# Trunk of FFN, attention with RWKV, and gated recurrence layers

A Trainium2 kernel in Tile, and a series of changes to it. Each change is traced through the code, then its result is given.

The kernel keeps the activations transposed in eight `x` tiles of 128 features by 512 tokens and runs the phases `0A12C3`: feed-forward layers, a mixed attention and RWKV layer, and a gated recurrence. `weights` loads each matrix into a `raw` tile and splits it into hi and lo F32R parts; `mm3` then adds three matmuls per block in PSUM. The mixed layer projects its inputs in `IN_ORDER`, inverts triangular blocks in `base_inverse` and `inverse_levels`, and runs the remaining steps in the sequence of `ORDER`. TensorE does the products, while VectorE, ScalarE and GpSimd do the elementwise work and DMAs carry weights and DRAM spills. Tile derives all waits from the tile accesses, and tiles of one tag share its slots in the order of their first writes.

## The inputs

The reference program's inputs, by name, type and shape:

~~~text
x: float32 [1, 512, 1024]
norm_ffn: float32 [2, 2, 1024]
ffn_w_gate: float32 [2, 2, 1024, 2816]
ffn_w_up: float32 [2, 2, 1024, 2816]
ffn_w_down: float32 [2, 2, 2816, 1024]
norm_mix: float32 [2, 1024]
ab_w_in: float32 [1, 1024, 3328]
ab_w_out: float32 [1, 1024, 1024]
att_rel_bias: float32 [1, 8, 257]
rwkv_mu: float32 [1, 1792]
rwkv_w0: float32 [1, 512]
rwkv_w_up: float32 [1, 64, 512]
rwkv_a0: float32 [1, 512]
rwkv_a_up: float32 [1, 64, 512]
rwkv_g_up: float32 [1, 128, 512]
rwkv_k_k: float32 [1, 512]
rwkv_k_a: float32 [1, 512]
rwkv_r_k: float32 [1, 8, 64]
rwkv_ln_w: float32 [1, 512]
rwkv_ln_b: float32 [1, 512]
rwkv_v0: float32 [0, 512]
rwkv_v_down: float32 [0, 512, 32]
rwkv_v_up: float32 [0, 32, 512]
c_w_in: float32 [1, 1024, 2560]
c_conv_w: float32 [1, 4, 1280]
c_conv_b: float32 [1, 1280]
c_wa: float32 [1, 10, 128, 128]
c_ba: float32 [1, 1280]
c_wx: float32 [1, 10, 128, 128]
c_bx: float32 [1, 1280]
c_lambda: float32 [1, 1280]
c_w_out: float32 [1, 1280, 1024]
norm_final: float32 [1024]
~~~

## The kernel

This version passes the check below. Parts that the changes do not touch are left out, as marked.

~~~python
from contextlib import ExitStack
import numpy as np
import concourse.bass as bass
import concourse.tile as tile
from concourse import mybir
from concourse.masks import make_identity
from concourse._compat import with_exitstack
F32 = mybir.dt.float32
F32R = mybir.dt.float32r
BF16 = mybir.dt.bfloat16
U32 = mybir.dt.uint32
AF = mybir.ActivationFunctionType
ALU = mybir.AluOpType
AX = mybir.AxisListType
PSUM = bass.MemoryType.PSUM
DRAM = bass.MemoryType.DRAM
P = 128
D = 1024
NT = 512
KD = D // P
DFF = 2816
NF = DFF // P
DR = 1280
NR = DR // P
EPS = 1e-6
PRIO = 200
ORDER = "P0 T0 S0 P1 R0 U0 L2 L1 X0 O0 W0 T1 M0 S1 N0 U1 R1 O1 R2 X1 W1 M1 P2 T2 P3 N1 T3 S2 R3 L3 O2 U2 X2 U3 W2 F M2 X3 N2 S3 O3 W3 M3 N3"
IN_ORDER = "D0 D1 K0 D2 V0 N0 M0 R0 K1 N1 D3 V1 M1 G0 R1 K2 N2 G1 K3 V2 M2 N3 M3 R2 R3 V3 G2 G3"
PRE = "Q0 Q1 Q2 B0 L0 Q3"
WARM = 8
FIRST = 256
DECAY = 0.606531
GN_EPS = 64e-5
DOWN_CHUNKS = ((0, 8), (8, 7), (15, 7))
VEC = {}
# ... lines 36 to 43 left out
NVEC = _at
class Trunk:
    def __init__(self, ctx, tc, ins, out, first):
        self.ctx, self.tc, self.nc, self.ins, self.out = ctx, tc, tc.nc, ins, out
        nc = self.nc
        pool = lambda name, bufs, **k: ctx.enter_context(tc.tile_pool(name=name, bufs=bufs, **k))
        self.cp = pool("const", 1)
        self.wp = pool("weights", 2)
        self.bp = pool("big", 3)
        self.xp = pool("x", 8)
        self.dp = pool("dram", 1, space=DRAM)
        self.mmp = pool("mm", 4, space=PSUM)
        self.auxp = pool("aux", 4, space=PSUM)
        self.n = 0
        warm = self.cp.tile([P, NT], F32, tag="sq", name="warm", bufs=2)
        nc.vector.memset(warm, 1.0)
        warm = warm.bitcast(BF16)[:, :NT]
        ps = self.aux_ps("warm")
        for _ in range(WARM):
            nc.tensor.matmul(ps, warm[:, 0:P], warm, start=True, stop=True)
        self.ahead = [
            self.wp.tile([P, 1024], F32, tag="raw", name=self.uid("raw"), bufs=4) for _ in first
        ]
        self.early = len(first)
        self.x = [self.xp.tile([P, NT], F32, tag="x", name=f"x{k}") for k in range(KD)]
        self.vec = self.cp.tile([P, NVEC], F32, name="vec")
        nc.scalar.dma_start(out=self.vec, in_=ins["vec"])
        self.ones = self.cp.tile([P, P], F32, name="ones")
        nc.gpsimd.memset(self.ones, 1.0)
        self.ones_r = self.cp.tile([P, P], F32R, name="ones_r")
        nc.vector.tensor_copy(self.ones_r, self.ones)
        self.ident = self.cp.tile([P, P], F32, name="ident")
        make_identity(nc, self.ident)
        self.eps = self.cp.tile([P, 1], F32, name="eps")
        nc.gpsimd.memset(self.eps, EPS)
        nc.scalar.activation(self.cp.tile([P, 1], F32, name="table"), self.eps, AF.Copy)
        for k in range(KD):
            nc.sync.dma_start(out=self.x[k], in_=ins["xT"][k])
            if k < 2 * len(first):
                i, c = k % len(first), slice(FIRST, D) if k >= len(first) else slice(0, FIRST)
                nc.sync.dma_start(out=self.ahead[i][:, c], in_=first[i][:, c])
    def uid(self, s):
        self.n += 1
        return f"{s}_{self.n}"
    def v(self, name, i=0, n=1):
        c = VEC[name] + i
        return self.vec[:, c : c + n]
    def mm_ps(self, what="mm"):
        return self.mmp.tile([P, NT], F32, tag="mm", name=self.uid(what))
    def aux_ps(self, what="aux"):
        return self.auxp.tile([P, NT], F32, tag="aux", name=self.uid(what))
    def split(self, hi, lo, src, lo_eng=None):
        nc = self.nc
        nc.scalar.activation(hi, src, AF.Copy)
        (lo_eng or nc.vector).tensor_tensor(lo, src, hi.bitcast(F32), ALU.subtract)
    def load(self, src, cols):
        raw = self.wp.tile([P, 1024], F32, tag="raw", name=self.uid("raw"), bufs=4)
        self.nc.sync.dma_start(out=raw[:, :cols], in_=src)
        return raw
    def weights(self, src, cols, lo_eng=None, at=None):
        nc = self.nc
        raw = self.ahead.pop(0) if self.ahead else self.load(src, cols)
        cuts = [0, FIRST, cols] if self.early else [0, cols]
        self.early = max(self.early - 1, 0)
        hi, lo = at or [
            self.wp.tile([P, 1024], F32R, tag=t, name=self.uid(t), bufs=2) for t in ("whi", "wlo")
        ]
        with self.tc.high_priority(offset=PRIO):
            for a, b in zip(cuts, cuts[1:]):
                self.split(hi[:, a:b], lo[:, a:b], raw[:, a:b], lo_eng)
        return hi, lo
    def mm3(self, ps, ah, al, bh, bl, start, stop):
        mm = self.nc.tensor.matmul
        mm(ps, ah, bh, start=start, stop=False)
        mm(ps, ah, bl, start=False, stop=False)
        mm(ps, al, bh, start=False, stop=stop)
    def norm_begin(self, gain):
        self.last = gain == VEC["norm_final"]
        if not self.last:
            self.xh = self.bp.tile([P, KD, NT], F32R, tag="big", name=self.uid("xh"))
            self.xl = self.bp.tile([P, KD, NT], F32R, tag="big", name=self.uid("xl"))
        self.gain = gain
        self.ss = self.cp.tile([P, NT], F32, tag="ss", name=self.uid("ss"))
    def norm_split(self, k):
        nc = self.nc
        x, g = self.x[k], self.vec[:, self.gain + k : self.gain + k + 1]
        nc.scalar.activation(self.xh[:, k], x, AF.Copy, scale=g)
        nc.vector.scalar_tensor_tensor(
            self.xl[:, k], x, g, self.xh[:, k].bitcast(F32), ALU.mult, ALU.subtract
        )
    def norm_square(self, k, first=False):
        nc = self.nc
        sq = self.cp.tile([P, NT], F32, tag="sq", name=self.uid("sq"), bufs=2) if k else self.ss
        if first:
            nc.gpsimd.tensor_tensor(sq, self.x[k], self.x[k], ALU.mult)
        else:
            nc.scalar.activation(sq, self.x[k], AF.Square)
        if k:
            eng = nc.gpsimd if k < KD - 1 and not first else nc.vector
            eng.tensor_tensor(self.ss, self.ss, sq, ALU.add)
    def norm_tile(self, k):
        if not self.last:
            self.norm_split(k)
        self.norm_square(k)
    def rsqrt(self, out, src, scale, bias):
        nc = self.nc
        nc.scalar.activation(out, src, AF.Sqrt, scale=scale, bias=bias)
        nc.vector.reciprocal(out, out)
    def norm_end(self):
        nc = self.nc
        ps = self.aux_ps("rms")
        parts = [self.cp.tile([P, NT], F32R, tag="sq", name=self.uid("ssp"), bufs=2) for _ in range(2)]
        self.split(*parts, self.ss)
        for i in range(2):
            nc.tensor.matmul(ps, self.ones_r, parts[i], start=i == 0, stop=i == 1)
        self.rs = self.cp.tile([P, NT], F32, tag="rs", name=self.uid("rs"))
        self.rsqrt(self.rs, ps, 1.0 / D, self.eps)
    def ffn(self, li, next_gain):
# ... lines 162 to 164 left out
        with tc.tile_pool(name=f"ffn{li}", bufs=1, reuse_waits="tile") as fp:
            hbig = self.bp.tile([P, 8, NT], F32R, tag="big", name=self.uid("hbig"))
            hh, hl = [], []
            for f in range(NF):
# ... lines 169 to 171 left out
                else:
                    hh.append(fp.tile([P, NT], F32R, name=f"hh{li}_{f}"))
                    hl.append(fp.tile([P, NT], F32R, name=f"hl{li}_{f}"))
            for f in range(NF):
                pss = [self.mm_ps("gu") for _ in range(2)]
                both, at = [(0,), (1,)], None
                if self.early:
                    both, at = [(0, 1)], hbig.rearrange("p (a b) n -> p a (b n)", b=2)[:, 2:4]
                for ss in both:
                    parts = []
                    for s in ss:
                        place = at if s == 0 else None
                        parts.append(self.weights(wgu[li, f, s], D, at=None if place is None else (at[:, 0], at[:, 1])))
                    for k in range(KD):
                        c = slice(k * P, (k + 1) * P)
                        for s, (wh, wl) in zip(ss, parts):
                            self.mm3(
                                pss[s], wh[:, c], wl[:, c], xh[:, k], xl[:, k], k == 0, k == KD - 1
                            )
                g = fp.tile([P, NT], F32, tag="g", name=self.uid("g"), bufs=2)
                nc.vector.tensor_tensor(g, pss[0], rs, ALU.mult)
                s = fp.tile([P, NT], F32, tag="s", name=self.uid("s"), bufs=2)
                nc.scalar.activation(s, g, AF.Silu)
                nc.gpsimd.tensor_tensor(s, s, rs, ALU.mult)
                h = fp.tile([P, NT], F32, tag="h", name=self.uid("h"), bufs=2)
                nc.vector.tensor_tensor(h, pss[1], s, ALU.mult)
                self.split(hh[f], hl[f], h)
            self.norm_begin(next_gain)
            if self.last:
                self.final_begin(fp)
            for m in range(KD - 1 if self.last else KD):
                ps = self.mm_ps("down")
                for f0, nf in DOWN_CHUNKS:
                    wh, wl = self.weights(wd[li, m, :, f0 * P : (f0 + nf) * P], nf * P)
                    for j in range(nf):
                        f = f0 + j
                        c = slice(j * P, (j + 1) * P)
                        self.mm3(ps, wh[:, c], wl[:, c], hh[f], hl[f], f == 0, f == NF - 1)
                x = self.x[m]
                nc.vector.scalar_tensor_tensor(x, ps, 0.5, x, ALU.mult, ALU.add)
                self.norm_tile(m)
                if self.last:
                    self.final_tile(m)
            if self.last:
                self.final_end(fp, wd[li, KD - 1], hh, hl)
            else:
                self.norm_end()
    def proj(self, src, xh, xl, lo_eng=None):
        wh, wl = self.weights(src, D, lo_eng)
        ps = self.mm_ps("proj")
        for k in range(KD):
            c = slice(k * P, (k + 1) * P)
            self.mm3(ps, wh[:, c], wl[:, c], xh[:, k], xl[:, k], k == 0, k == KD - 1)
        return ps
    def ab(self, next_gain):
        nc, tc = self.nc, self.tc
        xd = self.dp.tile([KD, P, NT], F32, name="xd")
        for k in range(KD):
            nc.sync.dma_start(out=xd[k], in_=self.x[k])
        self.gd = self.dp.tile([4, P, NT], F32, name="gd")
        self.rkvd = self.dp.tile([4, P, NT], F32, name="rkvd")
        ps = self.aux_ps("rst")
        for j in range(4):
            c = slice(j * P, (j + 1) * P)
            nc.tensor.matmul(ps[:, j : j + 1], self.ss[:, c], self.ones[:, 0:1], start=True, stop=True)
        self.rst = self.cp.tile([P, 4], F32, name="rst")
        self.rsqrt(self.rst, ps[:, 0:4], 1.0 / D, self.eps)
        with tc.tile_pool(name="ab", bufs=1, reuse_waits="tile") as rp:
            self.ab_consts(rp)
            self.mt = self.bp.tile([P, 32, P], F32, tag="big", name="mt")
            nc.gpsimd.memset(self.mt, 0.0)
            with tc.tile_pool(name="ab_in", bufs=1, reuse_waits="tile") as ep:
                self.lora(ep)
                self.dec, self.kv, self.kk, self.vv, self.rr, self.pairs = ({} for _ in range(6))
                step = {
                    "D": lambda p: self.rwkv_decay(p, rp, ep),
                    "K": lambda p: self.pair_k(p, ep),
# ... lines 249 to 253 left out
                }
                for o in IN_ORDER.split():
                    step[o[0]](int(o[1]))
            with ExitStack() as st:
                scope = lambda n: st.enter_context(tc.tile_pool(name=n, bufs=1, reuse_waits="tile"))
                tp = self.biasp = scope("ab_tri")
                self.xu = tp.tile([P, 32, P], F32, name="xu")
                self.xlo = tp.tile([P, 32, 64], F32, name="xlo")
                nc.gpsimd.memset(self.xu, 0.0)
                nc.gpsimd.memset(self.xlo, 0.0)
                self.z = tp.tile([P, 256], F32, name="z")
                self.z2 = tp.tile([P, NT], F32, name="z2")
                self.qkd = self.dp.tile([4, 2, 2, P, NT], F32, name="qkd")
                self.v_proj(rp)
                with tc.tile_pool(name="ab_inv", bufs=1, reuse_waits="tile") as ip:
# ... lines 269 to 272 left out
                self.tok = self.bp.tile([P, 8, NT], F32, tag="big", name="tok")
                self.probs = self.bp.tile([P, 2, 4, 4, P], F32, tag="big", name="probs")
                self.oa, self.ob = [], []
                self.ak, self.parts, self.rks, self.wkv = {}, {}, {}, {}
                step = {
                    "P": self.key_products,
                    "T": self.chunk_tokens,
# ... lines 280 to 287 left out
                    "O": lambda p: self.att_out(p, rp),
                }
                for o in ORDER.split():
                    if o == "F":
                        self.ahead.append(self.load(self.ins["wout"][0, 0], D))
                    else:
                        step[o[0]](int(o[1]))
                oa, ob = self.oa, self.ob
                self.x = []
                place = self.bp.tile([P, 4, 2 * NT], F32R, tag="big", name="wout_parts")
                self.out_part(0, oa, place, xd)
                self.norm_begin(next_gain)
                self.out_part(1, ob)
                self.norm_end()
    def ab_consts(self, rp):
        nc = self.nc
        self.blk = rp.tile([P, P], F32, name="blk")
        nc.gpsimd.memset(self.blk, 0.0)
        for h in range(2):
            nc.gpsimd.memset(self.blk[64 * h : 64 * h + 64, 64 * h : 64 * h + 64], 1.0)
        self.blk_r = rp.tile([P, P], F32R, name="blk_r")
        nc.vector.tensor_copy(self.blk_r, self.blk)
        self.ident2 = rp.tile([P, 64], F32, name="ident2")
        nc.vector.tensor_copy(self.ident2, self.ident[:, 0:64])
        nc.vector.tensor_copy(self.ident2[64:128], self.ident[64:128, 64:128])
        self.mask = rp.tile([P, 2, P], F32, name="mask")
        nc.gpsimd.memset(self.mask, 1.0)
        for i in range(2):
            nc.gpsimd.affine_select(
                out=self.mask[:, i], in_=self.mask[:, i], pattern=[[1, P]],
                compare_op=ALU.is_ge, fill=0.0, base=i - 1, channel_multiplier=-1,
            )
        self.gneps = rp.tile([P, 1], F32, name="gneps")
        nc.gpsimd.memset(self.gneps, GN_EPS)
        self.omu = rp.tile([P, 14], F32, name="omu")
        nc.vector.tensor_scalar(self.omu, self.v("mu", 0, 14), -1.0, 1.0, ALU.mult, ALU.add)
        self.dcs = rp.tile([P, 4, 3], F32, name="dcs")
    def shifted(self, m, ep, tag):
        nc = self.nc
        ps = self.proj(self.ins["rw"][m], self.xh, self.xl, self.nc.gpsimd)
        t = ep.tile([P, NT], F32, tag="pt", name=self.uid("pt"), bufs=2)
        nc.vector.tensor_tensor(t, ps, self.rs, ALU.mult)
        o = ep.tile([P, NT], F32, tag=tag, name=self.uid(tag), bufs=2 if m < 12 else 1)
        nc.scalar.activation(o, t, AF.Copy, scale=self.omu[:, m : m + 1])
        nc.vector.scalar_tensor_tensor(
            o[:, 1:], t[:, : NT - 1], self.v("mu", m), o[:, 1:], ALU.mult, ALU.add
        )
        return o
    def lora(self, ep):
        nc = self.nc
        self.up = ep.tile([P, 2, NT], F32, name="lora_up")
        nc.sync.dma_start(out=self.up, in_=self.ins["lora"])
        self.reset = ep.tile([P, 4, P + 1], F32, name="reset")
        nc.gpsimd.memset(self.reset, 1.0)
        nc.gpsimd.memset(self.reset[:, :, 0:1], 0.0)
        self.wa = self.shifted(12, ep, "lora_wa")
        nc.scalar.activation(self.wa[0:64], self.wa[0:64], AF.Tanh)
        self.gg = self.shifted(13, ep, "lora_g")
        nc.scalar.activation(self.gg, self.gg, AF.Sigmoid)
    def rwkv_decay(self, p, rp, ep):
# ... lines 348 to 350 left out
        keep = lambda s: rp.tile([P, NT], F32, tag="pp", name=f"{s}{p}", bufs=22)
# ... lines 352 to 354 left out
        e = ep.tile([P, 4, P + 1], F32, tag="e", name=self.uid("e"), bufs=4)
# ... lines 356 to 359 left out
        a = ep.tile([P, NT], F32, name=f"a{p}")
# ... lines 361 to 363 left out
        g = ep.tile([P, NT], F32, tag="g", name=self.uid("g"))
# ... lines 365 to 370 left out
        mid = ep.tile([P, 4, 1], F32, tag="mid", name=self.uid("mid"))
# ... lines 372 to 382 left out
    def pair_k(self, p, ep):
        nc = self.nc
        self.kv[p] = k = self.shifted(4 + p, ep, "k")
        self.kk[p] = kk = ep.tile([P, NT], F32, tag="kk", name=self.uid("kk"))
        nc.scalar.activation(kk, k, AF.Square, scale=self.v("k_k", p))
    def pair_norm(self, p):
        nc = self.nc
        kkt, rt, kh, kah, a = self.dec[p]
        k, kk = self.kv[p], self.kk[p]
        ps = self.aux_ps("kkn")
        nc.tensor.matmul(ps, self.blk, kk, start=True, stop=True)
        nc.vector.tensor_scalar(kk, ps, 1e-24, None, ALU.max)
        self.rsqrt(kk, kk, 1.0, 0.0)
        nc.vector.scalar_tensor_tensor(kk, k, self.v("k_k", p), kk, ALU.mult, ALU.mult)
        nc.vector.tensor_tensor(kkt, kk, kkt, ALU.mult)
        nc.vector.scalar_tensor_tensor(kah, kk, -1.0, kah, ALU.mult, ALU.mult)
    def pair_lmat(self, p):
        nc = self.nc
        kkt, rt, kh, kah, k2 = self.dec[p]
        self.products(self.mt[:, 8 * p : 8 * p + 8], kah, kkt, 0)
        nc.vector.scalar_tensor_tensor(k2, k2, 1.0, self.kv[p], ALU.add, ALU.mult)
        nc.gpsimd.tensor_tensor(kh, k2, kh, ALU.mult)
    def pair_v(self, p, rp, ep):
        nc = self.nc
        self.vv[p] = v = self.shifted(8 + p, ep, "vv")
        ps = self.aux_ps("vtr")
        for j in range(4):
            nc.tensor.transpose(ps[:, j * P : (j + 1) * P], v[:, j * P : (j + 1) * P], self.ident)
        vt = rp.tile([P, NT], F32, tag="pp", name=f"vt{p}", bufs=22)
        nc.scalar.activation(vt, ps, AF.Copy)
        self.pairs[p] = (*self.dec[p][:4], vt)
    def pair_r(self, p, ep):
        nc = self.nc
        _, rt, _, _, k2 = self.dec[p]
        self.rr[p] = r = self.shifted(p, ep, "r")
        nc.gpsimd.tensor_tensor(rt, r, rt, ALU.mult)
        nc.vector.scalar_tensor_tensor(r, r, self.v("r_k", p), k2, ALU.mult, ALU.mult)
    def pair_bonus(self, p):
        nc = self.nc
        v, ps = self.vv[p], self.aux_ps("rk_sum")
        nc.tensor.matmul(ps, self.blk, self.rr[p], start=True, stop=True)
        nc.vector.tensor_tensor(v, ps, v, ALU.mult)
        nc.sync.dma_start(out=self.rkvd[p], in_=v)
    def v_proj(self, rp):
        nc = self.nc
        vps = [self.mm_ps("vproj") for _ in range(4)]
        for i in range(4):
            wh, wl = self.weights(self.ins["av"][i], D, nc.gpsimd)
            for kk in range(2):
                k = 2 * i + kk
                c = slice(kk * NT, (kk + 1) * NT)
                for j in range(4):
                    t = slice(j * P, (j + 1) * P)
                    xh, xl = self.xh[:, k, t], self.xl[:, k, t]
                    mm, s, e = nc.tensor.matmul, k == 0, k == KD - 1
                    mm(vps[j], xh, wh[:, c], start=s, stop=False)
                    mm(vps[j], xh, wl[:, c], start=False, stop=False)
                    mm(vps[j], xl, wh[:, c], start=False, stop=e)
        self.av = []
        for j in range(4):
            t = rp.tile([P, NT], F32, name=f"av{j}")
            nc.vector.tensor_scalar(t, vps[j], self.rst[:, j : j + 1], None, ALU.mult)
            self.av.append(t)
    def qk_proj(self, p):
        nc = self.nc
        for i in range(2):
            ps = self.proj(self.ins["qk"][p, i], self.xh, self.xl, nc.gpsimd)
            t, hi = (
                self.cp.tile([P, NT], dt, tag="sq", name=self.uid("qk"), bufs=2) for dt in (F32, F32R)
            )
            if i == 0:
                nc.vector.scalar_tensor_tensor(t, ps, 0.125, self.rs, ALU.mult, ALU.mult)
            else:
                nc.vector.tensor_tensor(t, ps, self.rs, ALU.mult)
            self.split(hi, t.bitcast(F32R), t)
            nc.sync.dma_start(out=self.qkd[p, i, 0], in_=hi.bitcast(F32))
            nc.sync.dma_start(out=self.qkd[p, i, 1], in_=t)
        if p == 0:
            self.load_stacks(0)
    def stacked(self, p, i, h, parts):
        t = self.xp.tile([P, NT], F32R, tag="x", name=self.uid("stack"))
        for n, part in enumerate(parts):
            self.nc.sync.dma_start(
                out=t.bitcast(F32)[64 * n : 64 * n + 64], in_=self.qkd[p, i, part, 64 * h : 64 * h + 64]
            )
        return t
    def load_stacks(self, p):
        q = [self.stacked(p, 0, h, (0, 1)) for h in range(2)]
        k = [[self.stacked(p, 1, h, (part, part)) for part in range(2)] for h in range(2)]
        bias = []
        for h in range(2):
            b = self.biasp.tile([P, NT], F32, tag="bias", name=self.uid("bias"), bufs=2)
            self.nc.sync.dma_start(out=b, in_=self.ins["bias"][2 * p + h])
            bias.append(b)
        self.stacks = q, k, bias
    def att_probs(self, p, ap):
# ... lines 479 to 481 left out
        st = ap.tile([P, 2, 4, 2], F32, tag="st", name=self.uid("st"), bufs=2)
# ... lines 483 to 505 left out
    def att_out(self, p, rp):
        nc = self.nc
        hs = [slice(0, 64), slice(64, 128)]
        po = self.mm_ps("att_o")
        pr = self.probs
        for i in range(4):
            for h in range(2):
                ps = self.mm_ps("att_t")
                for j in range(i, 4):
                    t = slice(j * P, (j + 1) * P)
                    nc.tensor.transpose(ps[:, t], pr[:, h, j, i], self.ident)
                nc.scalar.activation(
                    pr[:, h, i:, i], ps[:, i * P :].rearrange("p (j t) -> p j t", t=P), AF.Copy
                )
            for h in range(2):
                nc.tensor.matmul(
                    po[hs[h], i * P :], self.av[i][:, p * P + 64 * h : p * P + 64 * h + 64],
                    pr[:, h, i:, i], start=i == 0, stop=i == 3,
                )
        self.oa.append(self.mixed(rp, po, f"oa{p}"))
    def two(self, rp, name):
        return [rp.tile([P, NT], F32R, tag="pp", name=name + s, bufs=22) for s in "hl"]
    def mixed(self, rp, o, name, parts=None):
        parts = parts or self.two(rp, name)
        self.split(*parts, o)
        return parts
    def head_sums(self, label, parts, src):
        ps = self.aux_ps(label)
        self.split(*parts, src)
        for i in range(2):
            self.nc.tensor.matmul(ps, self.blk_r, parts[i], start=i == 0, stop=i == 1)
        return ps
    def out_part(self, half, parts, place=None, xd=None):
        nc = self.nc
        for mp in range(4):
            at = place is not None and (place[:, mp % 2], place[:, 2 + mp % 2])
            wh, wl = self.weights(self.ins["wout"][half, mp], D, at=at)
            if half == 0:
                if mp < 3:
                    self.ahead.append(self.load(self.ins["wout"][half, mp + 1], D))
                for m in (2 * mp, 2 * mp + 1):
                    t = self.xp.tile([P, NT], F32, tag="x", name=f"xb{m}")
                    nc.sync.dma_start(out=t, in_=xd[m])
                    self.x.append(t)
            for mi in range(2):
                m = 2 * mp + mi
                ps = self.mm_ps("outp")
                for k in range(4):
                    c = slice((4 * mi + k) * P, (4 * mi + k + 1) * P)
                    self.mm3(ps, wh[:, c], wl[:, c], *parts[k], k == 0, k == 3)
                nc.vector.tensor_tensor(self.x[m], ps, self.x[m], ALU.add)
                if half == 1:
                    self.norm_tile(m)
    def base_inverse(self, ip):
        nc = self.nc
        l = ip.tile([P, 32, 32], F32, name="lblk")
        x = ip.tile([P, 32, 32], F32, name="xblk")
        tmp = ip.tile([P, 32, 32], F32, name="tblk")
        quads = [slice(32 * q, 32 * q + 32) for q in range(4)]
        for q in quads:
            nc.vector.transpose(l[q], self.mt[q, :, q].rearrange("p u t -> p t u"))
        nc.vector.memset(x, 0.0)
        nc.vector.memset(x.rearrange("p a b -> p (a b)")[:, 0 : 1024 : 33], 1.0)
        for i in range(1, 32):
            t = tmp[:, 0:i, 0:i]
            nc.vector.tensor_tensor(
                t, x[:, 0:i, 0:i].rearrange("p j c -> p c j"),
                l[:, i : i + 1, 0:i].to_broadcast([P, i, i]), ALU.mult,
            )
            nc.vector.tensor_reduce(out=x[:, i, 0:i], in_=t, axis=AX.X, op=ALU.add)
        for q in quads:
            nc.vector.transpose(self.xu[q, :, q].rearrange("p u t -> p t u"), x[q])
            nc.vector.transpose(
                self.xlo[q, :, q.start % 64 : q.start % 64 + 32].rearrange("p u s -> p s u"),
                x[q].rearrange("p i c -> p c i"),
            )
    def inverse_levels(self, p):
        nc = self.nc
        mm = nc.tensor.matmul
        hs = [slice(0, 64), slice(64, 128)]
        mt, xu, xl = (t[:, 8 * p : 8 * p + 8] for t in (self.mt, self.xu, self.xlo))
        b32 = lambda t: t[:, 0:256].rearrange("p (u b) -> p u b", b=32)
        z = b32(self.z)
        q = [slice(32 * i, 32 * i + 32) for i in range(4)]
        c = [slice(32 * u, 32 * u + 32) for u in range(8)]
        ps = self.aux_ps("lv1z")
        for u in range(8):
            for a in range(0, 4, 2):
                mm(ps[q[a + 1], c[u]], mt[q[a], u, q[a + 1]], xl[q[a], u, q[0]], start=True, stop=True)
        nc.vector.tensor_copy(z[q[1]], b32(ps[q[1]]))
        nc.scalar.activation(z[q[3]], b32(ps[q[3]]), AF.Copy)
        ps = self.aux_ps("lv1l")
        for u in range(8):
            mm(ps[q[1], c[u]], xu[q[1], u, q[1]], z[q[1], u], start=True, stop=True)
        nc.vector.tensor_copy(xl[q[1], :, q[0]], b32(ps[q[1]]))
        ps = self.aux_ps("lv1u")
        for u in range(8):
            for a in range(0, 4, 2):
                mm(ps[q[a], c[u]], z[q[a + 1], u], xu[q[a + 1], u, q[a + 1]], start=True, stop=True)
        nc.vector.tensor_copy(xu[q[0], :, q[1]], b32(ps[q[0]]))
        nc.scalar.activation(xu[q[2], :, q[3]], b32(ps[q[2]]), AF.Copy)
        z2 = self.z2.rearrange("p (u b) -> p u b", b=64)
        half2 = lambda t: t[:, 0:256].rearrange("p (u b) -> p u b", b=64)
        ps = self.aux_ps("lv2z")
        for u in range(8):
            c = slice(u // 2 * 64, u // 2 * 64 + 64)
            mm(ps[hs[u % 2], c], mt[0:64, u, 64:128], xl[0:64, u], start=True, stop=True)
        nc.vector.tensor_copy(z2[64:128, 0::2], half2(ps[0:64]))
        nc.scalar.activation(z2[64:128, 1::2], half2(ps[64:128]), AF.Copy)
        ps = self.aux_ps("lv2u")
        for u in range(8):
            c = slice(u // 2 * 64, u // 2 * 64 + 64)
            mm(ps[hs[u % 2], c], z2[64:128, u], xu[64:128, u, 64:128], start=True, stop=True)
        nc.vector.tensor_copy(xu[0:64, 0::2, 64:128], half2(ps[0:64]))
        nc.scalar.activation(xu[0:64, 1::2, 64:128], half2(ps[64:128]), AF.Copy)
    def slot(self, tag):
        return self.wp.tile(
            [P, 8, P], F32, tag=tag, name=self.uid(f"s3{tag}"), bufs=4 if tag == "raw" else 2
        )
    def products(self, dst, lhs, rhs, i):
        nc = self.nc
        pss = [self.aux_ps("prod") for _ in range(2)]
        for j in range(4):
            t = slice(j * P, (j + 1) * P)
            for h in range(2):
                hs = slice(64 * h, 64 * h + 64)
                nc.tensor.matmul(pss[h][:, t], lhs[hs, t], rhs[hs, t], start=True, stop=True)
        mask = self.mask[:, i : i + 1].bitcast(U32).to_broadcast([P, 4, P])
        out = [dst[:, 4 * h : 4 * h + 4] for h in range(2)]
        for h in range(2):
            nc.vector.copy_predicated(out[h], mask, pss[h].rearrange("p (c t) -> p c t", t=P))
        return out
    def key_products(self, p):
        ak = self.slot("whi")
        self.nc.gpsimd.memset(ak, 0.0)
        kkt, _, kh, _, _ = self.pairs[p]
        self.ak[p] = self.products(ak, kh, kkt, 0)
# ... lines 643 to 676 left out
    def chunk_solve(self, p, sp):
# ... lines 678 to 683 left out
        ug = sp.tile([P, 2, 4, P], F32, tag="ug", name=self.uid("ug"), bufs=2)
# ... lines 685 to 691 left out
    def chunk_states(self, p, sp):
# ... lines 693 to 696 left out
        kt = sp.tile([P, 3, 64], F32, tag="kt", name=self.uid("kt"), bufs=2)
        bd = sp.tile([P, 3, 64], F32, tag="bd", name=self.uid("bd"), bufs=2)
# ... lines 699 to 715 left out
        for j in range(1, 3):
# ... lines 717 to 719 left out
            s = sp.tile([P, 64], F32, tag=f"st{j}", name=self.uid("st"), bufs=2)
# ... lines 721 to 738 left out
    def rwkv_out(self, p, rp, sp):
# ... lines 740 to 745 left out
        g, rkv = (self.xp.tile([P, NT], F32, tag="x", name=self.uid(s)) for s in ("gl", "rkv"))
# ... lines 747 to 753 left out
        rq = sp.tile([P, NT], F32, tag="q", name=self.uid("rq"), bufs=1)[:, P:]
# ... lines 755 to 765 left out
        o = sp.tile([P, NT], F32, tag="o", name=self.uid("o"), bufs=1)
        nc.scalar.activation(o, po, AF.Copy)
        self.wkv[p] = o, g, rkv
    def rwkv_center(self, p, rp, sp):
        nc = self.nc
        o, g, rkv = self.wkv[p]
        q = sp.tile([P, NT], F32, tag="q", name=self.uid("q"), bufs=1)
        parts = self.two(rp, f"ob{p}")
        ps = self.head_sums("gn_mean", parts, o)
        nc.vector.scalar_tensor_tensor(o, ps, -1.0 / 64, o, ALU.mult, ALU.add)
        nc.scalar.activation(q, o, AF.Square)
        self.wkv[p] = o, g, rkv, q, parts
    def rwkv_norm(self, p, rp):
        nc = self.nc
        o, g, rkv, q, parts = self.wkv[p]
        ps = self.head_sums("gn_var", parts, q)
        self.rsqrt(q, ps, 1.0 / 64, self.gneps)
        nc.vector.scalar_tensor_tensor(o, o, self.v("ln_w", p), q, ALU.mult, ALU.mult)
        nc.vector.scalar_tensor_tensor(o, o, self.v("ln_b", p), rkv, ALU.add, ALU.add)
        nc.gpsimd.tensor_tensor(o, o, g, ALU.mult)
        self.ob.append(self.mixed(rp, o, f"ob{p}", parts))
    def rate(self, cp):
        nc = self.nc
        tile_ = lambda s: cp.tile([P, NR], F32, name=s)
# ... lines 790 to 807 left out
    def rglru(self, next_gain):
        nc, tc = self.nc, self.tc
        with tc.tile_pool(name="rg", bufs=1, reuse_waits="tile") as cp:
            pos, neg = self.rate(cp)
            slot = lambda s, n, dt=F32: cp.tile([P, NT], dt, tag=f"{s}{n}", name=self.uid(s))
            tmp = lambda s, bufs: cp.tile([P, NT], F32, tag=s, name=self.uid(s), bufs=bufs)
            rs_, bxs, ms, gs, yh, yl = [], [], [], [], [], []
            for n in range(NR):
                wr = cp.tile([P, 256], F32, tag="gwr", name=self.uid("gwr"), bufs=2)
                nc.sync.dma_start(out=wr, in_=self.ins["gates"][n])
                wh = cp.tile([P, 256], F32R, tag="gwh", name=self.uid("gwh"), bufs=2)
                wl = cp.tile([P, 256], F32R, tag="gwl", name=self.uid("gwl"), bufs=2)
                self.split(wh, wl, wr)
                ps = self.proj(self.ins["cin"][NR + n], self.xh, self.xl)
                xb = cp.tile([P, NT + 3], F32, tag="xb", name=self.uid("xb"), bufs=2)
# ... lines 823 to 832 left out
                xch = cp.tile([P, NT], F32R, tag="xch", name=self.uid("xch"), bufs=1)
                xcl = cp.tile([P, NT], F32R, tag="xcl", name=self.uid("xcl"), bufs=1)
# ... lines 835 to 882 left out
    def final_begin(self, fp):
        nc = self.nc
        self.fps = {(j, h): self.aux_ps("fin") for j in range(2) for h in range(2)}
        nc.scalar.activation(fp.tile([P, 1], F32, name="table"), self.eps, AF.Sqrt)
    def final_tile(self, m):
        self.nc.vector.tensor_scalar(self.x[m], self.x[m], self.v("norm_final", m), None, ALU.mult)
        for k in range(m - 1, m + (m == KD - 2)):
            for j in range(2 if k >= 0 else 0):
                self.final_transpose(j, k)
    def final_transpose(self, j, k):
        c = slice((k % 4) * P, (k % 4 + 1) * P)
        self.nc.tensor.transpose(
            self.fps[j, k // 4][:, c], self.x[k][:, j * P : (j + 1) * P], self.ident
        )
    def final_end(self, fp, src, hh, hl):
        nc = self.nc
        last = KD - 1
        parts = [
            self.bp.tile([P, 8 * NT], F32R, tag="big", name=self.uid("last")) for _ in range(2)
        ]
        for f0, nf in DOWN_CHUNKS:
            c = slice(f0 * P, (f0 + nf) * P)
            self.weights(src[:, c], nf * P, at=[t[:, c] for t in parts])
        x = self.x[last]
        sq = self.cp.tile([P, NT], F32, tag="sq", name="sq_last", bufs=2)
        for half in range(2):
            t = slice(256 * half, 256 * half + 256)
            js = (2 * half, 2 * half + 1)
            ps = self.mm_ps("down")
            for f in range(NF):
                if half == 1 and f == 16:
                    self.fps.update({(3, h): self.aux_ps("fin") for h in range(2)})
                    for j in js:
                        for k in range(last):
                            self.final_transpose(j, k)
                c = slice(f * P, (f + 1) * P)
                self.mm3(
                    ps[:, :256], *(w[:, c] for w in parts), hh[f][:, t], hl[f][:, t],
                    f == 0, f == NF - 1,
                )
            nc.vector.scalar_tensor_tensor(x[:, t], ps[:, :256], 0.5, x[:, t], ALU.mult, ALU.add)
            nc.scalar.activation(sq[:, t], x[:, t], AF.Square)
            nc.vector.tensor_scalar(x[:, t], x[:, t], self.v("norm_final", last), None, ALU.mult)
            for j in js:
                self.final_transpose(j, last)
            if half == 0:
                self.fps.update({(2, h): self.mm_ps("fin") for h in range(2)})
            ps = self.mm_ps("rst")
            for i, j in enumerate(js):
                c = slice(j * P, (j + 1) * P)
                for s in (self.ss, sq):
                    nc.tensor.matmul(
                        ps[:, i : i + 1], s[:, c], self.ones[:, 0:1], start=s is self.ss, stop=s is sq
                    )
            rst = fp.tile([P, 2], F32, name=self.uid("rstf"))
            self.rsqrt(rst, ps[:, 0:2], 1.0 / D, self.eps)
            for i, j in enumerate(js):
                o = self.wp.tile([P, 1024], F32, tag="raw", name=self.uid("out"), bufs=4)
                r = rst[:, i : i + 1]
                nc.vector.tensor_scalar(o[:, 0:NT], self.fps[j, 0], r, None, ALU.mult)
                nc.scalar.activation(o[:, NT:], self.fps[j, 1], AF.Copy, scale=r)
                nc.sync.dma_start(out=self.out[j * P : (j + 1) * P], in_=o)
@with_exitstack
def trunk_kernel(ctx: ExitStack, tc: tile.TileContext, ins: dict, out: bass.AP, phases="0A12C3"):
    first = {"A": [ins["rw"][12]], "C": [ins["cin"][NR]]}.get(phases[0])
    t = Trunk(ctx, tc, ins, out, first or [ins["gu"][int(phases[0]), 0, s] for s in range(2)])
    gain = lambda ph: VEC["norm_final"] if not ph else (
        VEC["norm_mix"] + 8 * (ph == "C") if ph in "AC" else VEC["norm_ffn"] + 8 * int(ph)
    )
    t.norm_begin(gain(phases[0]))
    for k in range(KD):
        t.norm_split(k)
    for k in range(KD):
        t.norm_square(k, True)
    t.norm_end()
    for i, ph in enumerate(phases):
        nxt = gain(phases[i + 1 : i + 2])
        if ph == "A":
            t.ab(nxt)
        elif ph == "C":
            t.rglru(nxt)
        else:
            t.ffn(int(ph), nxt)
def layout(inputs):
    a = {k: np.asarray(v) for k, v in inputs.items()}
    f = np.ascontiguousarray
    def wmat(w, kt, nt):
        lead = w.shape[:-2]
        c = w.shape[-1] // nt
        w = w.reshape(*lead, kt, P, nt, c)
        return np.moveaxis(np.moveaxis(w, -2, -4), -2, -3).reshape(*lead, nt, P, kt * c)
    out = {"xT": f(a["x"][0].T.reshape(KD, P, NT))}
    g = wmat(a["ffn_w_gate"].reshape(4, D, DFF), KD, NF)
    u = wmat(a["ffn_w_up"].reshape(4, D, DFF), KD, NF)
    out["gu"] = f(np.stack([g, u], 2))
    out["down"] = f(wmat(a["ffn_w_down"].reshape(4, DFF, D), NF, KD))
    w = a["ab_w_in"][0]
# ... lines 980 to 994 left out
    def put(name, arr):
        arr = arr.reshape(-1, P)
        vec[:, VEC[name] : VEC[name] + arr.shape[0]] = arr.T
# ... lines 998 to 1007 left out
def kernel(**inputs):
# ... lines 1009 to 1012 left out
    for name, arr in layout(inputs).items():
        arrays[f"in_{name}_dram"] = arr
        aps[name] = nc.dram_tensor(
            f"in_{name}_dram", arr.shape, mybir.dt.from_np(arr.dtype), kind="ExternalInput"
        ).ap()
    out = nc.dram_tensor("out_0_dram", (NT, D), F32, kind="ExternalOutput").ap()
# ... lines 1019 to 1023 left out
~~~

## The check

Each version is built for the chip and then run in the instruction-level simulator with its race detector on. The run must end, and the outputs must be finite and agree with the reference within bounds. A version can fail by a data race (a PSUM bank conflict among them), a semaphore race, a deadlock, NaN or inf, wrong values, a read of memory that it has not written, or a refusal by the build. The simulator fills memory that was never written with NaN and refuses most reads of bytes that still belong to an earlier tile. Tile gives a tile its slot at its first write; tiles of one tag take their slots in the order in which the code first writes them, while other ready work may be reordered; a deadlock over slots is found when the kernel is built.

## Change 1, to the kernel above

~~~diff
--- before.py
+++ after.py
@@ -24,7 +24,7 @@
 NR = DR // P
 EPS = 1e-6
 PRIO = 200
-ORDER = "P0 T0 S0 P1 R0 U0 L2 L1 X0 O0 W0 T1 M0 S1 N0 U1 R1 O1 R2 X1 W1 M1 P2 T2 P3 N1 T3 S2 R3 L3 O2 U2 X2 U3 W2 F M2 X3 N2 S3 O3 W3 M3 N3"
+ORDER = "P0 T0 S0 P1 R0 U0 L2 L1 X0 O0 W0 T1 M0 S1 N0 U1 R1 O1 R2 X1 W1 M1 P2 T2 P3 N1 T3 S2 R3 L3 O2 U2 X2 U3 W2 M2 X3 N2 S3 O3 W3 M3 N3"
 IN_ORDER = "D0 D1 K0 D2 V0 N0 M0 R0 K1 N1 D3 V1 M1 G0 R1 K2 N2 G1 K3 V2 M2 N3 M3 R2 R3 V3 G2 G3"
 PRE = "Q0 Q1 Q2 B0 L0 Q3"
 WARM = 8
~~~

The change drops the `F` step from `ORDER`, so the load of `wout[0, 0]` into a `raw` tile is no longer issued ahead of the last steps. Two things are to be checked: whether `weights` in `out_part` finds `self.ahead` in the state that gives each `mp` its own matrix, and whether the `raw` tiles still get their four slots in an order that cannot block.

`self.ahead` starts with the two tiles of `first`, and the first two `weights` calls of phase 0 pop both. In `out_part(0, oa, place, xd)` at `mp` 0 the list is empty, so `self.load(src, cols)` fetches `wout[0, 0]` itself. `self.ahead.append(self.load(self.ins["wout"][half, mp + 1], D))` runs for `mp` 0, 1 and 2, so `mp` 1, 2 and 3 pop matrices 1, 2 and 3. Half 1 finds the list empty and loads its own four. Each of the eight calls splits the matrix it names.

Tag `raw` has four slots. The removed tile held one from `F` on, across the eight steps from `M2` to `N3`; those steps now share the slots with one holder fewer. In every tag the tiles of `out_part` come after those of the steps, so no step waits for a slot that `out_part` holds, and the steps' `raw` tiles drain. Each `wout` tile is then freed by its own split, which writes in half 0 into `place`, a `big` tile that the steps' earlier tiles make room for, and in half 1 into `whi` and `wlo` slots that matmuls free. No circle forms.

Verdict: it passes the check.

Result: the version passed the check.

## Change 2, to the kernel above

~~~diff
--- before.py
+++ after.py
@@ -240,6 +240,7 @@
             self.ab_consts(rp)
             self.mt = self.bp.tile([P, 32, P], F32, tag="big", name="mt")
             nc.gpsimd.memset(self.mt, 0.0)
+            self.mtd = self.slot("raw").rearrange("p a (b c) -> p (a b) c", c=32)
             with tc.tile_pool(name="ab_in", bufs=1, reuse_waits="tile") as ep:
                 self.lora(ep)
                 self.dec, self.kv, self.kk, self.vv, self.rr, self.pairs = ({} for _ in range(6))
@@ -399,7 +400,11 @@
     def pair_lmat(self, p):
         nc = self.nc
         kkt, rt, kh, kah, k2 = self.dec[p]
-        self.products(self.mt[:, 8 * p : 8 * p + 8], kah, kkt, 0)
+        us = slice(8 * p, 8 * p + 8)
+        self.products(self.mt[:, us], kah, kkt, 0)
+        for q in range(4):
+            q = slice(32 * q, 32 * q + 32)
+            nc.scalar.activation(self.mtd[q, us], self.mt[q, us, q], AF.Copy)
         nc.vector.scalar_tensor_tensor(k2, k2, 1.0, self.kv[p], ALU.add, ALU.mult)
         nc.gpsimd.tensor_tensor(kh, k2, kh, ALU.mult)
     def pair_v(self, p, rp, ep):
@@ -558,32 +563,38 @@
                     self.norm_tile(m)
     def base_inverse(self, ip):
         nc = self.nc
-        l = ip.tile([P, 32, 32], F32, name="lblk")
+        l = ip.tile([P, 32, 32], F32, tag="lblk", name="lblk")
         x = ip.tile([P, 32, 32], F32, name="xblk")
-        tmp = ip.tile([P, 32, 32], F32, name="tblk")
+        tmp = ip.tile([P, 16, 16], F32, name="tblk")
         quads = [slice(32 * q, 32 * q + 32) for q in range(4)]
+        nc.vector.transpose(l, self.mtd.rearrange("p u t -> p t u"))
+        nc.gpsimd.memset(x, 0.0)
+        nc.gpsimd.memset(x.rearrange("p a b -> p (a b)")[:, 0 : 1024 : 33], 1.0)
+        flat = tmp.rearrange("p a b -> p (a b)")
+        for j in range(31):
+            n, c = 31 - j, j + 1
+            t = flat[:, : n * c].rearrange("p (a b) -> p a b", b=c)
+            nc.vector.tensor_tensor(
+                t, l[:, j + 1 :, j : j + 1].to_broadcast([P, n, c]),
+                x[:, j : j + 1, 0:c].to_broadcast([P, n, c]), ALU.mult,
+            )
+            nc.vector.tensor_tensor(x[:, j + 1 :, 0:c], x[:, j + 1 :, 0:c], t, ALU.add)
+        xl = ip.tile([P, 32, 32], F32, tag="lblk", name="xlblk")
+        xu = ip.tile([P, 32, 32], F32, name="xublk")
+        nc.vector.transpose(xl.rearrange("p u s -> p s u"), x.rearrange("p i c -> p c i"))
+        nc.vector.transpose(xu.rearrange("p u t -> p t u"), x)
+        self.xld, self.xud = xl, xu
+        for q in (0, 1):
+            nc.vector.tensor_copy(self.xlo[quads[q], :, quads[q]], xl[quads[q]])
         for q in quads:
-            nc.vector.transpose(l[q], self.mt[q, :, q].rearrange("p u t -> p t u"))
-        nc.vector.memset(x, 0.0)
-        nc.vector.memset(x.rearrange("p a b -> p (a b)")[:, 0 : 1024 : 33], 1.0)
-        for i in range(1, 32):
-            t = tmp[:, 0:i, 0:i]
-            nc.vector.tensor_tensor(
-                t, x[:, 0:i, 0:i].rearrange("p j c -> p c j"),
-                l[:, i : i + 1, 0:i].to_broadcast([P, i, i]), ALU.mult,
-            )
-            nc.vector.tensor_reduce(out=x[:, i, 0:i], in_=t, axis=AX.X, op=ALU.add)
-        for q in quads:
-            nc.vector.transpose(self.xu[q, :, q].rearrange("p u t -> p t u"), x[q])
-            nc.vector.transpose(
-                self.xlo[q, :, q.start % 64 : q.start % 64 + 32].rearrange("p u s -> p s u"),
-                x[q].rearrange("p i c -> p c i"),
-            )
+            nc.scalar.activation(self.xu[q, :, q], xu[q], AF.Copy)
     def inverse_levels(self, p):
         nc = self.nc
         mm = nc.tensor.matmul
         hs = [slice(0, 64), slice(64, 128)]
-        mt, xu, xl = (t[:, 8 * p : 8 * p + 8] for t in (self.mt, self.xu, self.xlo))
+        mt, xu, xl, xud, xld = (
+            t[:, 8 * p : 8 * p + 8] for t in (self.mt, self.xu, self.xlo, self.xud, self.xld)
+        )
         b32 = lambda t: t[:, 0:256].rearrange("p (u b) -> p u b", b=32)
         z = b32(self.z)
         q = [slice(32 * i, 32 * i + 32) for i in range(4)]
@@ -591,17 +602,17 @@
         ps = self.aux_ps("lv1z")
         for u in range(8):
             for a in range(0, 4, 2):
-                mm(ps[q[a + 1], c[u]], mt[q[a], u, q[a + 1]], xl[q[a], u, q[0]], start=True, stop=True)
+                mm(ps[q[a + 1], c[u]], mt[q[a], u, q[a + 1]], xld[q[a], u], start=True, stop=True)
         nc.vector.tensor_copy(z[q[1]], b32(ps[q[1]]))
         nc.scalar.activation(z[q[3]], b32(ps[q[3]]), AF.Copy)
         ps = self.aux_ps("lv1l")
         for u in range(8):
-            mm(ps[q[1], c[u]], xu[q[1], u, q[1]], z[q[1], u], start=True, stop=True)
+            mm(ps[q[1], c[u]], xud[q[1], u], z[q[1], u], start=True, stop=True)
         nc.vector.tensor_copy(xl[q[1], :, q[0]], b32(ps[q[1]]))
         ps = self.aux_ps("lv1u")
         for u in range(8):
             for a in range(0, 4, 2):
-                mm(ps[q[a], c[u]], z[q[a + 1], u], xu[q[a + 1], u, q[a + 1]], start=True, stop=True)
+                mm(ps[q[a], c[u]], z[q[a + 1], u], xud[q[a + 1], u], start=True, stop=True)
         nc.vector.tensor_copy(xu[q[0], :, q[1]], b32(ps[q[0]]))
         nc.scalar.activation(xu[q[2], :, q[3]], b32(ps[q[2]]), AF.Copy)
         z2 = self.z2.rearrange("p (u b) -> p u b", b=64)
~~~

The change gathers the diagonal blocks into `mtd`, rewrites the solve in `base_inverse` column by column, and has `inverse_levels` read the blocks from `xld` and `xud`. Two things are to be checked: whether the products `n * c` always fit the smaller `tmp`, and whether `xld` and `xud` keep their `ab_inv` storage until the last `inverse_levels` call has read them.

`n, c = 31 - j, j + 1` sum to 32, so `n * c` peaks at 16 × 16 = 256 for `j = 15`, exactly the size of `tmp`. That place holds.

`xl` and `xu` belong to `ab_inv`, whose `with` closes before the `ORDER` loop, yet `L3` there still reads `self.xld` and `self.xud`. Printed tiles outside take about 191 KiB per partition of the ≈208 usable (the Trainium skill, SBUF). `ab_inv` needs 13 KiB and the `sp` tiles 16, so the pool of the steps stands on its bytes, and its tiles on the bytes of `xl` or `xu`, `st` among them, wait for `L3`.

`att_probs(0)` therefore cannot write `st`. Its scores keep their PSUM slots; pair 0 keeps six stacks and both `bias` slots. Two stacks of the next pair fill the eight `x` slots, so `g, rkv` of `rwkv_out(0)` get none. `att_out(0)` cannot write its `pp` tiles `oa0`, so `rwkv_center(0)` cannot write `ob0`, later in that tag, nor the `aux` tile `gn_mean`, whose matmuls read `ob0`. `ORDER` puts every pair-0 step before `L3`, so `lv1z` of `L3`, later in tag `aux`, is never written. `xld` and `xud` are never released: the circle is closed.

Verdict: it deadlocks.

Result: the version deadlocked.

~~~text
DeadlockException: Deadlock detected!
Tile bias_585_4103 (needed by I-4104, InstDMACopy from kernel.py::480) is waiting for a slot of tag 'bias' of pool 'ab_tri' (bufs=2); all of that tag's slots are held by bias_519_3591, bias_520_3593.
Tile stack_581_4091 (needed by I-4092, InstDMACopy from kernel.py::470) is waiting for a slot of tag 'x' of pool 'x' (bufs=8); all of that tag's slots are held by stack_513_3573, stack_514_3576, stack_515_3579, stack_516_3582, stack_517_3585, stack_518_3588, stack_579_4085, stack_580_4088.
Tile s3wlo_672_4648 (needed by I-4650, InstMemset from kernel.py::745) is waiting for a slot of tag 'wlo' of pool 'weights' (bufs=2); all of that tag's slots are held by s3wlo_590_4121, s3wlo_591_4122.
[cut]
~~~

## Change 3, to the kernel above

~~~diff
--- before.py
+++ after.py
@@ -240,6 +240,7 @@
             self.ab_consts(rp)
             self.mt = self.bp.tile([P, 32, P], F32, tag="big", name="mt")
             nc.gpsimd.memset(self.mt, 0.0)
+            self.mtd = self.slot("raw").rearrange("p a (b c) -> p (a b) c", c=32)
             with tc.tile_pool(name="ab_in", bufs=1, reuse_waits="tile") as ep:
                 self.lora(ep)
                 self.dec, self.kv, self.kk, self.vv, self.rr, self.pairs = ({} for _ in range(6))
@@ -399,7 +400,11 @@
     def pair_lmat(self, p):
         nc = self.nc
         kkt, rt, kh, kah, k2 = self.dec[p]
-        self.products(self.mt[:, 8 * p : 8 * p + 8], kah, kkt, 0)
+        us = slice(8 * p, 8 * p + 8)
+        self.products(self.mt[:, us], kah, kkt, 0)
+        for q in range(4):
+            q = slice(32 * q, 32 * q + 32)
+            nc.scalar.activation(self.mtd[q, us], self.mt[q, us, q], AF.Copy)
         nc.vector.scalar_tensor_tensor(k2, k2, 1.0, self.kv[p], ALU.add, ALU.mult)
         nc.gpsimd.tensor_tensor(kh, k2, kh, ALU.mult)
     def pair_v(self, p, rp, ep):
@@ -560,25 +565,31 @@
         nc = self.nc
         l = ip.tile([P, 32, 32], F32, name="lblk")
         x = ip.tile([P, 32, 32], F32, name="xblk")
-        tmp = ip.tile([P, 32, 32], F32, name="tblk")
+        tmp = ip.tile([P, 16, 16], F32, name="tblk")
         quads = [slice(32 * q, 32 * q + 32) for q in range(4)]
-        for q in quads:
-            nc.vector.transpose(l[q], self.mt[q, :, q].rearrange("p u t -> p t u"))
-        nc.vector.memset(x, 0.0)
-        nc.vector.memset(x.rearrange("p a b -> p (a b)")[:, 0 : 1024 : 33], 1.0)
-        for i in range(1, 32):
-            t = tmp[:, 0:i, 0:i]
+        nc.vector.transpose(l, self.mtd.rearrange("p u t -> p t u"))
+        nc.gpsimd.memset(x, 0.0)
+        nc.gpsimd.memset(x.rearrange("p a b -> p (a b)")[:, 0 : 1024 : 33], 1.0)
+        flat = tmp.rearrange("p a b -> p (a b)")
+        for j in range(31):
+            n, c = 31 - j, j + 1
+            t = flat[:, : n * c].rearrange("p (a b) -> p a b", b=c)
             nc.vector.tensor_tensor(
-                t, x[:, 0:i, 0:i].rearrange("p j c -> p c j"),
-                l[:, i : i + 1, 0:i].to_broadcast([P, i, i]), ALU.mult,
+                t, l[:, j + 1 :, j : j + 1].to_broadcast([P, n, c]),
+                x[:, j : j + 1, 0:c].to_broadcast([P, n, c]), ALU.mult,
             )
-            nc.vector.tensor_reduce(out=x[:, i, 0:i], in_=t, axis=AX.X, op=ALU.add)
-        for q in quads:
-            nc.vector.transpose(self.xu[q, :, q].rearrange("p u t -> p t u"), x[q])
-            nc.vector.transpose(
-                self.xlo[q, :, q.start % 64 : q.start % 64 + 32].rearrange("p u s -> p s u"),
-                x[q].rearrange("p i c -> p c i"),
-            )
+            nc.vector.tensor_tensor(x[:, j + 1 :, 0:c], x[:, j + 1 :, 0:c], t, ALU.add)
+        xl = ip.tile([P, 32, 32], F32, tag="lblk", name="xlblk")
+        xu = ip.tile([P, 32, 32], F32, name="xublk")
+        nc.vector.transpose(xl.rearrange("p u s -> p s u"), x.rearrange("p i c -> p c i"))
+        nc.vector.transpose(xu.rearrange("p u t -> p t u"), x)
+        for p in range(4):
+            us = slice(8 * p, 8 * p + 8)
+            for q in quads:
+                if q.start < 96:
+                    c = slice(q.start % 64, q.start % 64 + 32)
+                    nc.vector.tensor_copy(self.xlo[q, us, c], xl[q, us])
+                nc.scalar.activation(self.xu[q, us, q], xu[q, us], AF.Copy)
     def inverse_levels(self, p):
         nc = self.nc
         mm = nc.tensor.matmul
~~~

The change gathers the diagonal blocks into `mtd` in a `raw` slot, solves column by column in `base_inverse`, and copies the transposed results into `xlo` and `xu`. Two things are to be checked: whether holding `mtd` from `pair_lmat` to `base_inverse` leaves the other `raw` tiles enough slots, and whether the copies fill every block of `xlo` that `inverse_levels` reads.

`mtd` takes a `raw` slot at its first write, the ScalarE copies of the first `pair_lmat`, and is last read by `nc.vector.transpose(l, self.mtd.rearrange("p u t -> p t u"))`. Three slots remain for the weights of `shifted`, `v_proj` and `qk_proj`. Each such tile is freed by its own `split`, whose `whi` and `wlo` outputs are freed by matmuls that read neither `mtd` nor a result of `base_inverse`. The three slots keep turning, and `mtd` is freed in `base_inverse`, which the code runs before the `ORDER` steps.

Four pairs times four quadrants fill all of `mtd`. Step `j` adds column `j` of `l` times the finished row `j`; `n * c` is at most 256, the size of `tmp`. `l` is last read at `j = 30`, before `xl` is first written.

The copies put quadrants 0, 1 and 2 into `xlo` at columns 0, 32 and 0. `lv1z` reads `xl[q[a], u, q[0]]` for `a` 0 and 2, both copied. `lv2z` reads `xl[0:64, u]`: two copied blocks, the one written after `lv1l`, and memset zeros above the diagonal. All four `xu` blocks are copied.

Verdict: it passes the check.

Result: the version passed the check.

## Change 4, on top of change 3

~~~diff
--- before.py
+++ after.py
@@ -563,7 +563,7 @@
                     self.norm_tile(m)
     def base_inverse(self, ip):
         nc = self.nc
-        l = ip.tile([P, 32, 32], F32, name="lblk")
+        l = ip.tile([P, 32, 32], F32, tag="lblk", name="lblk")
         x = ip.tile([P, 32, 32], F32, name="xblk")
         tmp = ip.tile([P, 16, 16], F32, name="tblk")
         quads = [slice(32 * q, 32 * q + 32) for q in range(4)]
@@ -583,13 +583,11 @@
         xu = ip.tile([P, 32, 32], F32, name="xublk")
         nc.vector.transpose(xl.rearrange("p u s -> p s u"), x.rearrange("p i c -> p c i"))
         nc.vector.transpose(xu.rearrange("p u t -> p t u"), x)
-        for p in range(4):
-            us = slice(8 * p, 8 * p + 8)
-            for q in quads:
-                if q.start < 96:
-                    c = slice(q.start % 64, q.start % 64 + 32)
-                    nc.vector.tensor_copy(self.xlo[q, us, c], xl[q, us])
-                nc.scalar.activation(self.xu[q, us, q], xu[q, us], AF.Copy)
+        self.xld, self.xud = xl, xu
+        for q in (0, 1):
+            nc.vector.tensor_copy(self.xlo[quads[q], :, quads[q]], xl[quads[q]])
+        for q in quads:
+            nc.scalar.activation(self.xu[q, :, q], xu[q], AF.Copy)
     def inverse_levels(self, p):
         nc = self.nc
         mm = nc.tensor.matmul
~~~

The change tags `l` explicitly, copies only two quadrants into `xlo`, merges the per-pair copies into `xu`, and stores `xl` and `xu` as `self.xld` and `self.xud`. Two things are to be checked: whether each `xlo` block that `inverse_levels` reads, in every call, holds the inverse, and whether every tile of `ab_inv` is read only while that pool is open.

`nc.gpsimd.memset(self.xlo, 0.0)` clears `xlo`, and `for q in (0, 1):` then copies two blocks: rows 0–31 at columns 0–31, and rows 32–63 at columns 32–63. Rows 64–127 keep zeros. `inverse_levels` still unpacks `(self.mt, self.xu, self.xlo)`, and its `lv1z` loop takes `a` 0 and 2. For `a = 2` the operand `xl[q[a], u, q[0]]` is rows 64–95, all zero, where the version it starts from had the inverse of that diagonal block.

So `ps[q[3]]` and `z[q[3]]` are zero, and after `lv1u` `xu[q[2], :, q[3]]` is filled with zeros in every call. `lv2u` multiplies by `xu[64:128, u, 64:128]`, which carries the loss into the upper half's columns 96–127.

The `ab_inv` tiles `xl` and `xu` are read by six copies inside `base_inverse`. `self.xld` and `self.xud` are names that this diff introduces and only assigns, so no read follows the pool's close. Every value is finite and every byte read was written, but the inverse is wrong for tokens 96–127 of each 128-token chunk.

Verdict: it gives wrong values.

Result: the version gave wrong values.

~~~text
output 0 (1, 512, 1024): relative error 3.025e-02 (under 2e-2 is asked for); farthest at (0, 102, 445): 7.056364059448242 for 4.846216678619385
~~~
